# A change to a kernel

A Trainium2 kernel in Tile. Each change is traced through the code before it is run; then its result is given, and at the end why.

## The inputs

From the reference program:

~~~python
D_MODEL = 1024
BATCH = 1
SEQ = 256
DEPTH = 2
N_MIXERS = 2
N_MLA_LAYERS = (DEPTH + 1) // 2
N_DIFF_LAYERS = DEPTH // 2
MLA_NOPE = 128
MLA_ROPE = 64
MLA_V = 128
MLA_HEADS = D_MODEL // MLA_V
MLA_Q_LORA = 384
MLA_KV_LORA = 256
MLA_ROPE_THETA = 10000.0
DIFF_HEAD_DIM = 64
DIFF_HEADS = D_MODEL // (2 * DIFF_HEAD_DIM)
DIFF_ROT_DIM = DIFF_HEAD_DIM // 4
ROPE_THETA = 500000.0
D_FF = 4 * D_MODEL
Q_BLOCK = 128
DEEPNORM_ALPHA = (2 * DEPTH) ** 0.25
DEEPNORM_BETA = (8 * DEPTH) ** -0.25
LN_EPS = 1e-5
RMS_EPS = 1e-6
N_MEM = 256
D_MIX = D_MODEL
XA_HEADS = 4
XA_HEAD_DIM = D_MODEL // 16
D_XA = XA_HEADS * XA_HEAD_DIM
D_TOK = D_MIX - D_XA
CONV_WIDTH = 3
ML_HEADS = 4
ML_HEAD_DIM = D_TOK // ML_HEADS
ML_CHUNK = 64
QK_CONV_WIDTH = 4
D_FF_2 = 256 * int(math.ceil(8 * D_MODEL / 3 / 256))
DEEPNORM_ALPHA_2 = (2.0 * DEPTH) ** 0.25
DEEPNORM_BETA_2 = (8.0 * DEPTH) ** -0.25
N_CONV_LAYERS = (DEPTH + 1) // 2
N_MLSTM_LAYERS = DEPTH // 2
D_IN_CONV = 3 * D_TOK + D_XA
def setup_inputs(seed=0):
    out = dict(first_inputs(seed))
    for name, value in second_inputs(seed + 1).items():
        if name != "x":
            out[name + "_2"] = value
    return out
def setup_inputs(seed=0):
    import zlib
    import numpy as np
    out = dict(_drawn_inputs(seed))
    spreads = {}
    factors = {'mla_q_norm': 8.0,
     'mla_kv_norm': 8.0,
     'diff_lambda_q1': 2.986,
     'diff_lambda_q2': 8.0,
     'diff_subln': 8.0,
     'head_norm_g_2': 8.0}
    for name, (base, spread) in spreads.items():
        noise = np.random.default_rng([zlib.crc32(name.encode()), seed]).standard_normal(out[name].shape)
        drawn = base * np.exp(spread * noise) if base else spread * noise
        out[name] = __import__('jax').numpy.asarray(drawn.astype(out[name].dtype))
    for name, factor in factors.items():
        out[name] = (out[name] * factor).astype(out[name].dtype)
    return out
~~~

## The kernel

This version passes the check below. Parts that the changes do not touch are left out, as marked.

~~~python
import math
from contextlib import ExitStack
import concourse.bass as bass
import concourse.tile as tile
from concourse import mybir
from concourse._compat import with_exitstack
F32 = mybir.dt.float32
F32R = mybir.dt.float32r
BF = mybir.dt.bfloat16
I32 = mybir.dt.int32
AF = mybir.ActivationFunctionType
OP = mybir.AluOpType
AXX = mybir.AxisListType.X
S, D = 256, 1024
ALPHA = 4.0 ** 0.25
LN_EPS, RMS_EPS = 1e-5, 1e-6
LAMBDA_INIT = 0.8 - 0.6 * math.exp(-0.3)
NEG = -1e30
TWO_PI = 2.0 * math.pi
# ... lines 20 to 27 stand in the diff
def two_blocks(ctx, tc, widths, wts, x_tok, pos, cst_in, rows_in, ln_in, out):
    nc = tc.nc
    V, A, G, PE, SP = nc.vector, nc.scalar, nc.gpsimd, nc.tensor, nc.sync
    cst_p = ctx.enter_context(tc.tile_pool(name="cst", bufs=1))
    b8_p = ctx.enter_context(tc.tile_pool(name="b8", bufs=N_B8))
    b4_p = ctx.enter_context(tc.tile_pool(name="b4", bufs=N_B4))
    s2_p = ctx.enter_context(tc.tile_pool(name="s2", bufs=N_S2))
    sm_p = ctx.enter_context(tc.tile_pool(name="sm", bufs=4))
    ps_p = ctx.enter_context(tc.tile_pool(name="ps", bufs=8, space=bass.MemoryType.PSUM))
    ctx.enter_context(tc.manual_schedule())
    def b8(dt=F32):
        return b8_p.tile([128, 2048], dt, name="b8", tag="b8")
    def t4(dt=F32):
        return b4_p.tile([128, 1024], dt, name="b4", tag="b4")
    def s2(dt=F32):
        return s2_p.tile([128, 520], dt, name="s2", tag="s2")
    def bank():
# ... lines 45 to 51 stand in the diff
            self.h, self.lo, self.uses = h, lo, uses
        def view(self, k):
            self.h, self.lo = kn(self.h, k), kn(self.lo, k)
            return self
        def used(self):
            self.uses -= 1
            if self.uses == 0:
                st["live"] -= 1
    def load():
        while st["load"] < len(widths) and len(loaded) < N_RAW:
            n, own = widths[st["load"]]
            r = b8()
            SP.dma_start(r[:, :n], bass.AP(tensor=wts.tensor, offset=wts.offset + st["off"], ap=[[n, 128], [1, n]]))
            loaded.append((r, n, own))
            st["load"] += 1
            st["off"] += 128 * n
    def cut(r, n, h, lo):
        A.activation(h, r[:, :n], AF.Copy)
        V.tensor_tensor(lo, r[:, :n], h, op=OP.subtract)
    def split_next():
        if not loaded or not loaded[0][2] or st["live"] >= st["limit"]:
            return False
        r, n, _ = loaded.pop(0)
        h, lo = b8(F32R)[:, :n], b8(F32R)[:, :n]
        cut(r, n, h, lo)
        st["live"] += 1
# ... lines 78 to 86 stand in the diff
        while not ready:
            load()
            assert split_next(), ("no room", st)
        load()
        w = ready.pop(0)
        assert w.h.shape[1] == n, (w.h.shape, n, st)
        w.uses = uses
        st["next"] += 1
        return w
    def nxt_into(n, h, lo):
        load()
        assert not ready and not loaded[0][2]
        r, m, _ = loaded.pop(0)
        assert m == n
        cut(r, n, h, lo)
        st["next"] += 1
        load()
    due = []
    def defer(n, fn):
        due.append([n, fn])
        return due[-1]
# ... lines 108 to 121 left out
    def flush():
        while due:
            for d in due:
                d[0] -= 1
            for d in [d for d in due if d[0] <= 0]:
                due.remove(d)
                d[1]()
    def kn(t, k):
        return t.rearrange("p (k n) -> p k n", k=k)
# ... lines 131 to 139 left out
    ident = cst[:, C_ID:C_ID + 128]
# ... lines 141 to 147 left out
    X = [t4(), t4()]
# ... lines 149 to 151 left out
        SP.dma_start(rows, bass.AP(tensor=rows_in.tensor, offset=rows_in.offset, ap=[[0, 128], [1, R_HN]]))
    def split(h, lo, src):
        A.activation(h, src, AF.Copy)
        V.tensor_tensor(lo, src, h, op=OP.subtract)
    def mm_ws(o, wh, wl, xh, xl, nk, c0, first=True):
# ... lines 157 to 165 left out
    def rsqrt(y, v, scale, eps, n):
        ve, v2, t = sm(n), sm(n), sm(n)
        V.tensor_scalar(ve, v, scale, eps, op0=OP.mult, op1=OP.add)
        V.tensor_scalar(y.bitcast(I32), ve.bitcast(I32), -0.5, float(0x5F3759DF), op0=OP.mult, op1=OP.add)
        V.tensor_scalar(v2, ve, -0.5, None, op0=OP.mult)
        for _ in range(3):
            if n == 1:
                V.scalar_tensor_tensor(t, y, v2, y, op0=OP.mult, op1=OP.mult)
            else:
                V.tensor_tensor(t, y, y, op=OP.mult)
                V.tensor_tensor(t, t, v2, op=OP.mult)
            V.scalar_tensor_tensor(y, t, 1.5, y, op0=OP.add, op1=OP.mult)
    ln_i = [0]
    def ln_params():
        i = ln_i[0]
        ln_i[0] += 1
        g = b8()
# ... lines 183 to 197 stand in the diff
            V.scalar_tensor_tensor(r[:, c], r[:, c], rs, b[:, c], op0=OP.mult, op1=OP.add)
        return r
    def to_k(y, n, t, xh, xl):
        for c in range(0, n, 4):
            m = min(4, n - c)
            pt = bank().rearrange("p (k n) -> p k n", k=4)[:, :m]
            for k in range(m):
                PE.transpose(pt[:, k], y[:, (c + k) * 128:(c + k + 1) * 128], ident)
            split(xh[:, c:c + m, t * 128:(t + 1) * 128], xl[:, c:c + m, t * 128:(t + 1) * 128], pt)
    class Proj:
# ... lines 208 to 211 left out
        def unit(self, t, w, k0):
# ... lines 213 to 215 left out
                k = k0 + j
                self.seen[t] += 1
                mm_xs([(self.acc[t][n], j * 1024 + n * 512, 512) for n in range(2)], self.ah(k, t), self.al(k, t),
                      w.h, w.lo, self.seen[t] == 1, self.seen[t] == self.nk)
# ... lines 220 to 229 stand in the diff
            if t and late:
                force(late)
            y = layer_norm(X[t], pr.acc[t], res, eps, g, b)
            Y.append(y)
# ... lines 234 to 242 stand in the diff
            if k not in got:
                got[k] = nxt(2048)
            return got[k]
        return [((lambda k=k: get(k)), k) for k in ks]
    def unit_xs(o, c0, n, xh, xl, w, t, k0, k1, nk):
        tb = slice(t * 128, (t + 1) * 128)
        for k in range(k0, k1):
            mm_xs([(o, c0, n)], xh[:, k, tb], xl[:, k, tb], w.h[:, k - k0], w.lo[:, k - k0], k == 0, k == nk - 1)
        w.used()
        tick()
    def unit_ws(o, w, xh, xl, nk, c0):
        mm_ws(o, w.h, w.lo, xh, xl, nk, c0)
        w.used()
        tick()
    def ffn(X, xh, xl, late, npairs, glu, last=False):
        st["limit"] = 6
        def act(hf, a, u):
            if glu:
                sg = s2()[:, :512]
# ... lines 262 to 270 left out
        def head():
            tiles = []
            m = 2 if glu else 4
            for t in range(2):
                if t:
                    force(late)
                for q in range(2):
# ... lines 278 to 287 left out
                    def turn(hf=hf, q=q, t=t, tb=slice(t * 128, (t + 1) * 128)):
                        p2 = kn(bank(), 4)[:, :m]
                        for c in range(m):
                            PE.transpose(p2[:, c], hf[:, c * 128:(c + 1) * 128], ident)
                        for c in range(m // 2):
                            p = m // 2 * q + c
                            if t == 0:
                                H[p] = halves()
                            split(H[p][:, 0, :, tb], H[p][:, 1, :, tb], p2[:, 2 * c:2 * c + 2])
                    defer(2, turn)
        def up(p):
# ... lines 299 to 305 left out
            hf = kn(s2()[:, :512], 2)
            act(hf, pts[0], pts[-1])
            H[p] = halves()
            split(H[p][:, 0], H[p][:, 1], hf)
        pr = None
        head()
        for p in range(2 if glu else 4, npairs):
            up(p)
            if p == 4:
                flush()
            if p >= 4:
                pr = pr or Proj(lambda k, t: H[k // 2][:, 0, k % 2, t * 128:(t + 1) * 128],
                                lambda k, t: H[k // 2][:, 1, k % 2, t * 128:(t + 1) * 128], 2 * npairs)
                w = nxt(2048)
                for t in range(2):
                    pr.unit(t, w, 2 * (p - 4))
        res, eps = (2 * ALPHA, 4 * LN_EPS) if glu else (ALPHA, LN_EPS)
        units = tail_units([2 * p for p in range(npairs - 4, npairs)])
        return finish(pr, units, units, X, res, eps, last)
# ... lines 325 to 333 stand in the diff
        for j in range(2):
            unit_ws(pt[:, j], w, mh, ml, 8, j * 128)
        A.activation(kT, pt, AF.Copy)
        w = nxt(2048).view(8)
        pt = kn(bank(), 2)
        for mb in range(2):
            unit_xs(pt[:, mb], 0, 256, mh, ml, w, mb, 0, 8, 8)
        A.activation(v, pt, AF.Copy)
        MEM.append((kT, v))
    ang = cst_p.tile([128, 2, 40], F32, name="ang")
    cs = cst_p.tile([128, 2, 2, 40], F32, name="cs")
    def reduce_angle(dst, src, turn, period):
# ... lines 346 to 349 left out
        n = s2()[:, :80].rearrange("p (a b) -> p a b", a=2)
        V.tensor_scalar(n, src, 1.0 / period, turn, op0=OP.mult, op1=OP.add)
        V.tensor_scalar(n, n, 12582912.0, None, op0=OP.add)
        V.tensor_scalar(n, n, 12582912.0, None, op0=OP.subtract)
# ... lines 354 to 356 left out
    def rope_tables():
        posf = sm(2)
        V.tensor_copy(posf, posi)
        for t in range(2):
            V.tensor_scalar(ang[:, t], cst[:, C_INVF:C_INVF + 40], posf[:, t:t + 1], None, op0=OP.mult)
        reduce_angle(ang, ang, 0.0, 1024 * TWO_PI)
        for q in range(2):
            an = s2()[:, :80].rearrange("p (a b) -> p a b", a=2)
            reduce_angle(an, ang, 0.25 if q == 0 else 0.0, TWO_PI)
            if q == 0:
                V.tensor_scalar(an, an, math.pi / 2, None, op0=OP.add)
            V.tensor_scalar(an, an, 3.1415925, -3.1415925, op0=OP.min, op1=OP.max)
            A.activation(cs[:, q], an, AF.Sin)
    def rope(dst, src, t, c0, n, heads):
        cos = cs[:, 0, t, None, c0:c0 + n].to_broadcast([128, heads, n])
        sin = cs[:, 1, t, None, c0:c0 + n].to_broadcast([128, heads, n])
        a = s2()[:, :heads * 2 * n].rearrange("p (h q n) -> p h q n", h=heads, q=2)
        b = s2()[:, :heads * 2 * n].rearrange("p (h q n) -> p h q n", h=heads, q=2)
        V.tensor_tensor(a[:, :, 0], src[:, :, 0], cos, op=OP.mult)
        V.tensor_tensor(a[:, :, 1], src[:, :, 1], cos, op=OP.mult)
        V.tensor_tensor(b[:, :, 0], src[:, :, 1], sin, op=OP.mult)
        V.tensor_tensor(b[:, :, 1], src[:, :, 0], sin, op=OP.mult)
        V.tensor_tensor(dst[:, :, 0], a[:, :, 0], b[:, :, 0], op=OP.subtract)
        V.tensor_tensor(dst[:, :, 1], a[:, :, 1], b[:, :, 1], op=OP.add)
    def softmax_parts(banks, scale, sizes):
        n = len(banks)
        mx, ss = sm(n), sm(n)
        for i, s in enumerate(banks):
            V.reduce_max(mx[:, i:i + 1], s, axis=AXX)
        V.tensor_scalar(mx, mx, -scale, None, op0=OP.mult)
        for i, (s, p) in enumerate(zip(banks, sizes)):
            A.activation(p, s, AF.Exp, bias=mx[:, i:i + 1], scale=scale, accum_out=ss[:, i:i + 1])
        V.reciprocal(ss, ss)
        return ss
    def mla(X):
        xh, xl = x0h, x0l
        pq, pk = [bank() for _ in range(2)], [bank() for _ in range(2)]
        def dq_unit(t, w, k):
            tb = slice(t * 128, (t + 1) * 128)
            mm_xs([(pq[t][:, :384], 0, 384), (pk[t][:, :320], 384, 320)], xh[:, k, tb], xl[:, k, tb],
                  w[0], w[1], k == 0, k == 7)
        for k in range(2):
            w = nxt(704)
            for t in range(2):
                dq_unit(t, (w.h, w.lo), k)
                w.used()
# ... lines 403 to 429 stand in the diff
        qpe = kn(qpe[:, :1024], 4)
        def turn_c():
            for c in range(5):
                pt = bank()[:, :256]
                for t in range(2):
                    PE.transpose(pt[:, t * 128:(t + 1) * 128], c_t[t][:, c * 128:(c + 1) * 128], ident)
# ... lines 436 to 448 stand in the diff
            qr = t4()[:, :512]
            def turn_q(qr=qr, t=t):
                p2 = kn(bank(), 4)
                for c in range(4):
                    PE.transpose(p2[:, c], qr[:, c * 128:(c + 1) * 128], ident)
                A.activation(qpe[:, :, t * 128:(t + 1) * 128], p2, AF.Copy)
            unit_xs(pt, 0, 512, ch, cl, w, t, 0, 3, 3)
            rope(qr.rearrange("p (h q n) -> p h q n", h=8, q=2), pt.rearrange("p (h q n) -> p h q n", h=8, q=2),
                 t, 0, 32, 8)
            defer(4, turn_q)
        qn, kk, v = kn(b8(), 8), kn(b8(), 8), kn(b8(), 2)
        for i in range(2):
            w = nxt(1536, 4).view(3)
            for hp in range(2):
                pt = kn(bank(), 2)
                for j in range(2):
                    unit_ws(pt[:, j], w, ch, cl, 3, (2 * hp + j) * 128)
                A.activation(qn[:, 4 * i + 2 * hp:4 * i + 2 * hp + 2], pt, AF.Copy)
        w = nxt(2048, 4).view(2)
        for hp in range(4):
# ... lines 469 to 475 left out
        scale = 192.0 ** -0.5
        oh, ol = kn(b8(F32R), 8), kn(b8(F32R), 8)
        P, T, O = {}, {}, {}
        def scores(h):
            if h >= 8:
                return
            hp, j = divmod(h, 2)
# ... lines 483 to 491 left out
            ss = softmax_parts([sc[:, :128], sc[:, 128:]], scale, [p[:, :128], p[:, 128:]])
# ... lines 493 to 501 left out
        def values(h):
            hp, j = divmod(h, 2)
            if j == 0:
                O[hp] = kn(bank(), 2)
            hc = slice(h * 128, (h + 1) * 128)
# ... lines 507 to 511 left out
        w = nxt(2048).view(2)
        for t in range(2):
            tb = slice(t * 128, (t + 1) * 128)
            pt = [bank(), bank()]
            for k in range(2):
                mm_xs([(pt[n], n * 512, 512) for n in range(2)], ch[:, 3 + k, tb], cl[:, 3 + k, tb],
# ... lines 518 to 520 left out
            for n in range(2):
                A.activation(v[:, t, n * 512:(n + 1) * 512], pt[n], AF.Copy)
            scores(1 + t)
        st["limit"] = 4
        pr = Proj(lambda k, t: oh[:, k, t * 128:(t + 1) * 128], lambda k, t: ol[:, k, t * 128:(t + 1) * 128], 8)
        units = tail_units([0, 2, 4, 6])
        for h in range(8):
            turn_p(h)
            scores(h + 3)
            if h % 2 and h >= 3:
# ... lines 531 to 536 stand in the diff
        lam, pr = sm(4), s2()[:, :128]
        V.tensor_tensor(pr, rows[:, R_LAM:R_LAM + 128], rows[:, R_LAM + 128:R_LAM + 256], op=OP.mult)
        V.reduce_sum(lam[:, 0:2], pr.rearrange("p (a b) -> p a b", a=2), axis=AXX)
        A.activation(lam[:, 0:2], lam[:, 0:2], AF.Exp)
        V.tensor_tensor(lam[:, 2:3], lam[:, 1:2], lam[:, 0:1], op=OP.subtract)
        nlam = sm_p.tile([128, 1], F32, name="nlam", bufs=1)
        V.tensor_scalar(nlam, lam[:, 2:3], LAMBDA_INIT, None, op0=OP.subtract)
        subs = sm_p.tile([128, 1], F32, name="subs", bufs=1)
        V.tensor_scalar(subs, cst[:, C_SUB:C_SUB + 1], 1.0 - LAMBDA_INIT, None, op0=OP.mult)
        qT, kT, v = kn(b8(), 8), kn(b8(), 8), kn(b8(), 2)
        def done(n, t, pt):
            if n >= 4:
                A.activation(v[:, t, (n - 4) * 512:(n - 3) * 512], pt, AF.Copy)
                return
            qs = s2()[:, :512]
            A.activation(qs, pt, AF.Copy)
            hv = qs.rearrange("p (h d) -> p h d", d=64)[:, :, :16].rearrange("p h (q n) -> p h q n", q=2)
            pv = pt.rearrange("p (h d) -> p h d", d=64)[:, :, :16].rearrange("p h (q n) -> p h q n", q=2)
            rope(hv, pv, t, 32, 8, 8)
            def turn():
                p2 = kn(bank(), 4)
                for c in range(4):
                    PE.transpose(p2[:, c], qs[:, c * 128:(c + 1) * 128], ident)
                dst = (qT if n < 2 else kT)[:, 4 * (n % 2):4 * (n % 2) + 4, t * 128:(t + 1) * 128]
                A.activation(dst, p2, AF.Copy)
            defer(2, turn)
        scale = 64.0 ** -0.5
        o = [t4(), t4()]
        P, T, O = {}, {}, {}
        def scores(h):
# ... lines 567 to 577 left out
            ss = softmax_parts([q[:, a:z] for a, z in ((0, 128), (128, 384)) for q in sc], scale,
# ... lines 579 to 591 left out
        def values(h):
# ... lines 593 to 595 left out
            po, aT = O[hg], T[h]
            hc, oc = slice(h * 128, (h + 1) * 128), slice(hh * 128, (hh + 1) * 128)
# ... lines 598 to 602 left out
            for t in range(2):
                sq, ss, rs = s2()[:, :512], sm(4), sm(4)
# ... lines 605 to 617 left out
        tiles = []
# ... lines 619 to 628 left out
        for n in range(2, 6):
            if n == 5:
                flush()
                scores(0)
            pts = [bank(), bank()]
            for i in range(2):
                w = nxt(2048).view(4)
                for t in range(2):
                    unit_xs(pts[t], 0, 512, xh, xl, w, t, 4 * i, 4 * i + 4, 8)
# ... lines 638 to 640 left out
        for h in range(8):
            turn_p(h)
            scores(h + 2)
            values(h)
            if h in (5, 6):
# ... lines 646 to 652 stand in the diff
        return finish(pr, units, units, X, ALPHA, LN_EPS)
    def cross(qT, mem, mix_h, mix_l, first, step):
        kT, v = mem
        scale = 64.0 ** -0.5
        O = {}
        def scores(h):
            hp, j = divmod(h, 2)
            pr = slice(64 * j, 64 * j + 64)
            sb = kn(bank(), 2)
            for t in range(2):
                PE.matmul(sb[:, t], qT[pr, hp, t * 128:(t + 1) * 128], kT[pr, hp], start=True, stop=True)
            mx, ss = sm(2), sm(2)
            V.reduce_max(mx, sb, axis=AXX)
            V.tensor_scalar(mx, mx, -scale, None, op0=OP.mult)
            p = kn(s2()[:, :512], 2)
            for t in range(2):
                A.activation(p[:, t], sb[:, t], AF.Exp, bias=mx[:, t:t + 1], scale=scale, accum_out=ss[:, t:t + 1])
            V.reciprocal(ss, ss)
# ... lines 671 to 673 left out
        def turn(h, p):
            pt = kn(bank(), 2)
            for t in range(2):
                for m in range(2):
                    PE.transpose(pt[:, m, t * 128:(t + 1) * 128], p[:, t, m * 128:(m + 1) * 128], ident)
            pT = kn(s2()[:, :512], 2)
            A.activation(pT, pt, AF.Copy)
            defer(1, lambda: values(h, pT))
        def values(h, pT):
            hp, j = divmod(h, 2)
# ... lines 684 to 692 left out
    def conv_layer(X, xh, xl, late, mem):
        st["limit"] = 5
        mix_h, mix_l = kn(b8(F32R), 8), kn(b8(F32R), 8)
        qT = s2_p.tile([128, 2, 256], F32, name="xq", bufs=1)
        def conv(i, cx, pb):
            ac = kn(s2()[:, :512], 2)
            for j in range(2):
                def cw(q):
                    c = C_CW + 3 * (2 * i + j) + q
                    return cst[:, c:c + 1]
                V.tensor_scalar(ac[:, j], cx[:, j, 2:], cw(2), None, op0=OP.mult)
                V.scalar_tensor_tensor(ac[:, j], cx[:, j, :256], cw(0), ac[:, j], op0=OP.mult, op1=OP.add)
                V.scalar_tensor_tensor(ac[:, j], cx[:, j, 1:257], cw(1), ac[:, j], op0=OP.mult, op1=OP.add)
            V.tensor_tensor(ac, ac, pb, op=OP.mult)
            split(mix_h[:, 2 * i:2 * i + 2], mix_l[:, 2 * i:2 * i + 2], ac)
# ... lines 708 to 711 left out
        tiles = []
        cx0, bT = padded(), kn(s2()[:, :512], 2)
        for t in range(2):
            if t:
                force(late)
            tb = slice(t * 128, (t + 1) * 128)
            p1, p2 = bank(), bank()
            for q in range(4):
# ... lines 720 to 723 left out
                if q == 1:
                    ct = s2()[:, :512]
# ... lines 726 to 729 left out
            def turn(ct=ct, bq=bq, t=t, tb=tb):
                pa, pb = bank(), bank()[:, :256]
                for c in range(2):
                    PE.transpose(pa[:, c * 128:(c + 1) * 128], ct[:, c * 128:(c + 1) * 128], ident)
                    PE.transpose(pa[:, 256 + c * 128:256 + (c + 1) * 128], bq[:, c * 128:(c + 1) * 128], ident)
                    PE.transpose(pb[:, c * 128:(c + 1) * 128], bq[:, 256 + c * 128:256 + (c + 1) * 128], ident)
                V.tensor_copy(cx0[:, :, 2 + t * 128:2 + (t + 1) * 128], kn(pa[:, :256], 2))
                A.activation(bT[:, :, tb], kn(pa[:, 256:], 2), AF.Copy)
                A.activation(qT[:, :, tb], kn(pb, 2), AF.Copy)
                if t:
                    conv(0, cx0, bT)
            defer(1 + t, turn)
        cross(qT, mem, mix_h, mix_l, 2, 2)
        for i in (1, 2):
            pts = []
            for _ in range(3):
                w = nxt(2048).view(8)
                pt = kn(bank(), 2)
                for j in range(2):
                    unit_ws(pt[:, j], w, xh, xl, 8, j * 128)
                pts.append(pt)
            pc, px, pb = pts
            cc, cx = kn(s2()[:, :512], 2), padded()
            A.activation(cc, pc, AF.Copy)
            V.tensor_tensor(cx[:, :, 2:], cc, px, op=OP.mult)
            conv(i, cx, pb)
# ... lines 756 to 782 stand in the diff
            V.tensor_scalar(z, e, 2.0, None, op0=OP.add)
            V.reciprocal(z, z)
            V.tensor_tensor(z, z, e, op=OP.mult)
            V.tensor_tensor(z2, z, z, op=OP.mult)
            V.tensor_scalar(e, z2, 1.0 / 17, None, op0=OP.mult)
            for q in range(15, 1, -2):
                V.scalar_tensor_tensor(e, e, 1.0 / q, z2, op0=OP.add, op1=OP.mult)
# ... lines 790 to 796 stand in the diff
            PE.matmul(pf[:, 1], tri, lf[:, 1], start=True, stop=False)
            PE.matmul(pf[:, 1], ones, lf[:, 0], start=False, stop=True)
            V.tensor_tensor(ga, li, pf, op=OP.subtract)
# ... lines 800 to 823 stand in the diff
                PE.transpose(pm[:, t], mm[:, t, h:h + 1].to_broadcast([128, 128]), ident)
            md = kn(s2()[:, :256], 2)
            V.tensor_tensor(md, pm, maskp[:, None, :].to_broadcast([128, 2, 128]), op=OP.add)
            w = W[h // 2][:, h % 2]
# ... lines 828 to 842 stand in the diff
            if t:
                gates()
# ... lines 845 to 866 stand in the diff
            ps = bank()[:, :384]
            PE.matmul(ps[:, :256], qk[:, 3 + j, :128], qk[:, j], start=True, stop=False)
            PE.matmul(ps[:, :256], qk[pr, 5, :128], qk[pr, 2], start=False, stop=True)
            PE.matmul(ps[:, 256:], qk[:, 3 + j, 128:], qk[:, j, 128:], start=True, stop=False)
            PE.matmul(ps[:, 256:], qk[pr, 5, 128:], qk[pr, 2, 128:], start=False, stop=True)
            sc = s2()[:, :384]
# ... lines 873 to 897 stand in the diff
            for i in range(3):
                w = nxt(2048).view(8)
                pt = kn(bank(), 2)
                for j in range(2):
                    unit_ws(pt[:, j], w, xh, xl, 8, j * 128)
# ... lines 903 to 939 stand in the diff
    s = diff(*s)
    s = ffn(*s, 16, False)
    s = ffn(*s, 11, True)
    s = conv_layer(*s, MEM[0])
# ... lines 944 to 946 left out
    ffn(*s, 11, True, last=True)
    assert st["next"] == len(widths)
def _pack(I):
    import numpy as np
    tiles, kinds = [], []
    def put(w, kt=None, own=True):
        k = w.shape[0] // 128
        kt = kt or k
        for k0 in range(0, k, kt):
            m = min(kt, k - k0)
            tiles.append(w[k0 * 128:(k0 + m) * 128].reshape(m, 128, -1).transpose(1, 0, 2).reshape(128, -1))
            kinds.append(own)
# ... lines 959 to 988 left out
    for n in range(6):
        put(a["diff_w_qkv"][0][:, n * 512:(n + 1) * 512], 4)
    put(a["mem_2"][0].T, own=False)
    for c in (0, 256):
        cols(a["w_kv_mem_2"][1], c)
    put(a["diff_w_o"][0], 2)
# ... lines 995 to 1002 left out
    put(a["w_out_2"][0][768:])
    put(a["w_out_2"][0][:768], 2)
    ffn2(0, 1)
    ffn2(1, 0)
    w = a["w_in_mlstm_2"][0]
# ... lines 1008 to 1013 stand in the diff
            for j in range(2):
                c = base + (2 * hp + j) * 192
                chunks.append(list(range(c, c + 128)))
# ... lines 1017 to 1023 stand in the diff
    ffn2(1, 1)
    widths = [(t.shape[1], own) for t, own in zip(tiles, kinds)]
    flat = np.empty(sum(t.size for t in tiles), np.float32)
    o = 0
    for t in tiles:
# ... lines 1029 to 1074 left out
~~~

## The check

Each version is built for the chip and then run in the instruction-level simulator with its race detector on. The run must end, and the outputs must be finite and agree with the reference within bounds. A version can fail by a data race, a semaphore race, a deadlock, NaN or inf, wrong values, a read of memory that it has not written, or a refusal by the build. The simulator fills memory that was never written with NaN and refuses most reads of bytes that still belong to an earlier tile. Tile gives a tile its slot at its first write; tiles of one tag take their slots in the order in which the code first writes them, while other ready work may be reordered; a deadlock over slots is found when the kernel is built. The race detector takes semaphore waits and drains, with what follows from them, as order. Queue order serves between TensorE's matmuls and transposes, except in the row-tile case below; on another engine it does not order a compute instruction's write after an earlier compute instruction's read, whatever the distance. It also counts as data races, when nothing orders them, two engines on one PSUM bank and 32-partition quadrant, reads included; two matmuls from different row tiles of one tiling mode into one bank and quadrant; and two Pool instructions in which different Q7 cores both read or both write the same 16 partitions, the cores being counted from each operand's start partition. A wait on an engine's compute instruction covers its earlier compute instructions. Most reads of SBUF or PSUM bytes last written under another tensor's name are refused, padding included.

## Change 1, to the kernel above

~~~diff
--- before.py
+++ after.py
@@ -20,8 +20,8 @@
 C_ID, C_MASK, C_MASKP, C_TRI, C_INVF = 0, 128, 256, 384, 512
 C_QN, C_KVN, C_SUB, C_CW, C_QKC = 552, 555, 557, 558, 576
 C_COLS = 576 + 48
-N_B8, N_B4, N_S2, N_RAW = 17, 10, 6, 2
-HOLD = (0, 0)
+N_B8, N_B4, N_S2, N_RAW = 18, 9, 5, 2
+PLAN = {6: ((1, 0, 1, 0), (0, 0, 0, 0)), 5: ((1, 0, 1, 1), (0, 0, 0, 0)), 4: ((1, 0, 1, 1), (1, 0, 0, 0))}
 R_LAM, R_BG, R_HN = 0, 256, 264
 R_COLS = 264 + 768
 @with_exitstack
@@ -45,7 +45,7 @@
         return ps_p.tile([128, 512], F32, name="bank", tag="bank")
     def sm(n=8, dt=F32):
         return sm_p.tile([128, 8], dt, name="sm", tag="sm", bufs=24)[:, :n]
-    st = {"load": 0, "off": 0, "next": 0, "live": 0, "limit": 3, "hold": 0}
+    st = {"load": 0, "off": 0, "next": 0, "live": 0, "limit": 3, "plan": []}
     loaded, ready = [], []
     class Tile:
         def __init__(self, h, lo, uses):
@@ -78,9 +78,7 @@
         ready.append(Tile(h, lo, 0))
         return True
     def pump():
-        if st["hold"] > 0:
-            st["hold"] -= 1
-        else:
+        if st["plan"].pop(0) if st["plan"] else True:
             split_next()
         load()
     def nxt(n, uses=2):
@@ -183,15 +181,14 @@
         SP.dma_start(g, bass.AP(tensor=ln_in.tensor, offset=ln_in.offset + i * 2048, ap=[[0, 128], [1, 2048]]))
         return g[:, :1024], g[:, 1024:]
     def layer_norm(xt, acc, res, eps, g, b):
-        r, su, mean, ss, rs = t4(), sm(2), sm(2), sm(1), sm(1)
+        r, su, mean, ss, rs = t4(), sm(2), sm(1), sm(1), sm(1)
         for n in range(2):
             c = slice(n * 512, n * 512 + 512)
             V.scalar_tensor_tensor(r[:, c], xt[:, c], res, acc[n], op0=OP.mult, op1=OP.add, accum_out=su[:, n:n + 1])
-        V.tensor_scalar(mean[:, 0:1], su[:, 0:1], su[:, 1:2], 1.0 / D, op0=OP.add, op1=OP.mult)
-        V.tensor_scalar(mean[:, 1:2], mean[:, 0:1], -1.0, None, op0=OP.mult)
+        V.tensor_scalar(mean, su[:, 0:1], su[:, 1:2], -1.0 / D, op0=OP.add, op1=OP.mult)
         sq = s2_p.tile([128, 1040], BF, name='sq', tag='s2')[:, :1024]
-        A.activation(sq, r, AF.Square, bias=mean[:, 1:2], accum_out=ss)
-        V.scalar_tensor_tensor(r, r, mean[:, 0:1], g, op0=OP.subtract, op1=OP.mult)
+        A.activation(sq, r, AF.Square, bias=mean, accum_out=ss)
+        V.scalar_tensor_tensor(r, r, mean, g, op0=OP.add, op1=OP.mult)
         rsqrt(rs, ss, 1.0 / D, eps, 1)
         for n in range(2):
             c = slice(n * 512, n * 512 + 512)
@@ -220,10 +217,14 @@
             w.used()
             tick()
     def finish(pr, first, second, X, res, eps, last=False):
-        Y, xh, xl, late = [], None, None, None
+        Y, late = [], None
         g, b = ln_params()
-        if not last:
-            xh, xl = kn(b8(F32R), 8), kn(b8(F32R), 8)
+        st["limit"] = 6
+        new = []
+        def turn(y, t):
+            if not new:
+                new.extend(kn(b8(F32R), 8) for _ in range(2))
+            to_k(y, 8, t, *new)
         for t, units in enumerate((first, second)):
             for w, k in units:
                 pr.unit(t, w() if callable(w) else w, k)
@@ -234,9 +235,9 @@
             if last:
                 SP.dma_start(out[t * 128:(t + 1) * 128], y)
             else:
-                late = defer(3, lambda y=y, t=t: to_k(y, 8, t, xh, xl))
-                st["hold"] = HOLD[t]
-        return Y, xh, xl, late
+                late = defer(3, lambda y=y, t=t: turn(y, t))
+                st["plan"] = list(PLAN[st["limit"]][t])
+        return Y, *(new or (None, None)), late
     def tail_units(ks):
         got = {}
         def get(k):
@@ -325,9 +326,11 @@
     def masked(o, last):
         PE.matmul(o, idb, maskb, start=False, stop=last)
     MEM = []
-    def mem_kv():
+    def mem_load():
         mh, ml = kn(b8(F32R), 8), kn(b8(F32R), 8)
         nxt_into(2048, mh.rearrange("p k n -> p (k n)"), ml.rearrange("p k n -> p (k n)"))
+        return mh, ml
+    def mem_kv(mh, ml):
         kT, v = s2_p.tile([128, 2, 256], F32, name="memk", bufs=2), s2_p.tile([128, 2, 256], F32, name="memv", bufs=2)
         w = nxt(2048).view(8)
         pt = kn(bank(), 2)
@@ -403,27 +406,30 @@
         for i in range(1, 4):
             x_piece(i)
             w = nxt(1408).view(2)
-            if i == 1:
-                rope_tables()
             for t in range(2):
                 for j in range(2):
                     dq_unit(t, (w.h[:, j], w.lo[:, j]), 2 * i + j)
                 w.used()
                 tick()
+        mh, ml = mem_load()
+        split_next()
+        split_next()
         late_loads()
-        c_t = []
+        ss, rs = sm(4), sm(4)
+        c_t = [t4(), t4()]
         for t in range(2):
-            ss, rs, ct = sm(2), sm(2), t4()
-            A.activation(ct[:, :384], pq[t][:, :384], AF.Square, accum_out=ss[:, 0:1])
-            A.activation(ct[:, 384:640], pk[t][:, :256], AF.Square, accum_out=ss[:, 1:2])
-            V.tensor_scalar(ss[:, 0:1], ss[:, 0:1], 256.0 / 384.0, None, op0=OP.mult)
-            rsqrt(rs, ss, 1.0 / 256, RMS_EPS, 2)
-            V.tensor_scalar(ct[:, :384], pq[t][:, :384], rs[:, 0:1], None, op0=OP.mult)
-            V.tensor_scalar(ct[:, 384:640], pk[t][:, :256], rs[:, 1:2], None, op0=OP.mult)
-            ke = ct[:, 640:768].rearrange("p (d q n) -> p d q n", d=2, q=2)
-            rope(ke[:, 0:1], pk[t][:, None, 256:320].rearrange("p h (q n) -> p h q n", q=2), t, 0, 32, 1)
-            V.tensor_copy(ke[:, 1:2], ke[:, 0:1])
-            c_t.append(ct)
+            A.activation(c_t[t][:, :384], pq[t][:, :384], AF.Square, accum_out=ss[:, 2 * t:2 * t + 1], scale=(256.0 / 384.0) ** 0.5)
+            A.activation(c_t[t][:, 384:640], pk[t][:, :256], AF.Square, accum_out=ss[:, 2 * t + 1:2 * t + 2])
+        rsqrt(rs, ss, 1.0 / 256, RMS_EPS, 4)
+        for t in range(2):
+            V.tensor_scalar(c_t[t][:, :384], pq[t][:, :384], rs[:, 2 * t:2 * t + 1], None, op0=OP.mult)
+            V.tensor_scalar(c_t[t][:, 384:640], pk[t][:, :256], rs[:, 2 * t + 1:2 * t + 2], None, op0=OP.mult)
+        def rope_k():
+            rope_tables()
+            for t in range(2):
+                ke = c_t[t][:, 640:768].rearrange("p (d q n) -> p d q n", d=2, q=2)
+                rope(ke[:, 0:1], pk[t][:, None, 256:320].rearrange("p h (q n) -> p h q n", q=2), t, 0, 32, 1)
+                V.tensor_copy(ke[:, 1:2], ke[:, 0:1])
         ch, cl = kn(b8(F32R), 8), kn(b8(F32R), 8)
         qpe = b8()
         kpe = qpe[:, 1024:1280]
@@ -436,13 +442,17 @@
                 gc = cst[:, C_QN + c:C_QN + c + 1]
                 A.activation(ch[:, c], pt, AF.Copy, scale=gc)
                 V.scalar_tensor_tensor(cl[:, c], pt, gc, ch[:, c], op0=OP.mult, op1=OP.subtract)
+            rope_k()
+        def turn_k():
             pt = bank()[:, :256]
             for t in range(2):
                 PE.transpose(pt[:, t * 128:(t + 1) * 128], c_t[t][:, 640:768], ident)
             V.tensor_copy(kpe, pt)
-        d = defer(3, turn_c)
-        mem_kv()
+        d = defer(2, turn_c)
+        defer(6, turn_k)
+        mem_kv(mh, ml)
         force(d)
+        st["limit"] = 4
         w = nxt(1536).view(3)
         for t in range(2):
             pt = bank()
@@ -531,6 +541,8 @@
                 w, k = units[h // 2 - 1]
                 pr.unit(0, w(), k)
             values(h)
+        pump()
+        pump()
         return finish(pr, units[3:], units, X, ALPHA, LN_EPS)
     def diff(X, xh, xl, late):
         st["limit"] = 4
@@ -646,7 +658,7 @@
                 turn_o(0, h - 5)
         defer(2, lambda: turn_o(1, 0))
         defer(3, lambda: turn_o(1, 1))
-        mem_kv()
+        mem_kv(*mem_load())
         flush()
         pr = Proj(lambda k, t: oh[:, k, t * 128:(t + 1) * 128], lambda k, t: ol[:, k, t * 128:(t + 1) * 128], 8)
         units = tail_units([0, 2, 4, 6])
@@ -756,27 +768,25 @@
         flush()
         return mix_out(X, mix_h, mix_l)
     def mix_out(X, mix_h, mix_l):
-        st["limit"] = 4
         pr = Proj(lambda k, t: mix_h[:, k, t * 128:(t + 1) * 128], lambda k, t: mix_l[:, k, t * 128:(t + 1) * 128], 8)
         units = tail_units([6, 0, 2, 4])
         return finish(pr, units, units, X, ALPHA, LN_EPS)
     def mlstm_layer(X, xh, xl, late, mem):
-        st["limit"] = 4
+        st["limit"] = 6
         v = kn(b8()[:, :1544], 2)
         vh = v.rearrange("p t (h d) -> p t h d", h=4)
         G.memset(vh[:, :, :, 192:193], 1.0)
-        def small(n):
-            return s2_p.tile([128, 2, n], F32, name=f"g{st['next']}_{len(names)}", tag=f"g{len(names)}", bufs=1)
-        names = []
-        def col():
-            names.append(0)
-            return small(4)
-        gt = s2_p.tile([128, 2, 8], F32, name="gt", bufs=1)
+        def small(n, name):
+            return s2_p.tile([128, 2, n], F32, name=name, tag=name, bufs=1)
+        gt = small(8, "gt")
         li, fx = gt[:, :, :4], gt[:, :, 4:8]
-        e, z, z2, lf, ga, fs, mm, en = (col() for _ in range(8))
+        e, z, z2, lf, ga, fs, mm, en = (small(4, f"g{i}") for i in range(8))
         mask, maskp = cst[:, C_MASK:C_MASK + 128], cst[:, C_MASKP:C_MASKP + 128]
         tri = cst[:, C_TRI:C_TRI + 128]
         W = [t4().rearrange("p (h n) -> p h n", h=2)[:, :, :384] for _ in range(2)]
+        qT = s2_p.tile([128, 2, 256], F32, name="xq", bufs=1)
+        hn = t4()[:, :768]
+        SP.dma_start(hn, bass.AP(tensor=rows_in.tensor, offset=rows_in.offset + R_HN, ap=[[0, 128], [1, 768]]))
         def gates():
             V.scalar_tensor_tensor(e, fx, -1.0, fx, op0=OP.mult, op1=OP.min)
             A.activation(e, e, AF.Exp)
@@ -790,7 +800,7 @@
             V.scalar_tensor_tensor(e, e, 1.0, z, op0=OP.add, op1=OP.mult)
             V.tensor_scalar(z, fx, 0.0, None, op0=OP.min)
             V.scalar_tensor_tensor(lf, e, -2.0, z, op0=OP.mult, op1=OP.add)
-            defer(2, sums)
+            defer(3, sums)
         def sums():
             pf = bank()[:, :8].rearrange("p (t h) -> p t h", t=2)
             PE.matmul(pf[:, 0], tri, lf[:, 0], start=True, stop=True)
@@ -800,24 +810,22 @@
             V.tensor_copy(fs, pf)
             defer(1, maxima)
         def maxima():
-            for hp in range(2):
-                pa = bank().rearrange("p (h t n) -> p h t n", h=2, t=2)
-                for j in range(2):
-                    for t in range(2):
-                        h = 2 * hp + j
-                        PE.transpose(pa[:, j, t], ga[:, t, h:h + 1].to_broadcast([128, 128]), ident)
-                tmp = s2()[:, :512].rearrange("p (t h n) -> p t h n", t=2, h=2)
-                for t in range(2):
-                    V.tensor_tensor(tmp[:, t], pa[:, :, t], mask[:, None, :].to_broadcast([128, 2, 128]), op=OP.add)
-                    V.reduce_max(mm[:, t, 2 * hp:2 * hp + 2], tmp[:, t], axis=AXX)
-                m0 = sm(2)
-                V.reduce_max(m0, pa[:, :, 0], axis=AXX)
-                V.tensor_tensor(mm[:, 1, 2 * hp:2 * hp + 2], mm[:, 1, 2 * hp:2 * hp + 2], m0, op=OP.max)
-            V.tensor_scalar(mm, mm, 0.0, None, op0=OP.max)
+            pa = bank()[:4, :256]
+            for t in range(2):
+                PE.transpose(pa[:, t * 128:(t + 1) * 128], ga[:, t], ident)
+            gT = s2()[:4, :512]
+            V.tensor_copy(gT[:, :256], pa)
+            V.tensor_tensor_scan(gT[:, 256:], gT[:, :256], gT[:, :256], 0.0, op0=OP.max, op1=OP.max)
+            defer(1, lambda: maxima_t(gT))
+        def maxima_t(gT):
+            pm = bank()[:, :8].rearrange("p (t h) -> p t h", t=2)
+            for t in range(2):
+                PE.transpose(pm[:, t], gT[:, 256 + t * 128:256 + (t + 1) * 128], ident[:4, :4])
+            V.tensor_copy(mm, pm)
             V.tensor_tensor(en, fs, mm, op=OP.add)
             A.activation(en, en, AF.Exp, scale=-1.0)
             for h in range(4):
-                defer(3 + h, lambda h=h: decay(h))
+                defer(1 + h, lambda h=h: decay(h))
         def decay(h):
             pm = kn(bank()[:, :256], 2)
             for t in range(2):
@@ -828,15 +836,15 @@
             A.activation(w[:, :128], md[:, 0], AF.Exp, bias=ga[:, 0, h:h + 1], scale=-1.0)
             A.activation(w[:, 128:256], pm[:, 1], AF.Exp, bias=ga[:, 0, h:h + 1], scale=-1.0)
             A.activation(w[:, 256:], md[:, 1], AF.Exp, bias=ga[:, 1, h:h + 1], scale=-1.0)
-        gv, va = [], []
+        tiles = []
         for t in range(2):
             if t:
                 force(late)
             p = bank()[:, :264]
             for i in range(2):
                 if t == 0:
-                    gv.append(nxt(4 * 264).view(4))
-                unit_xs(p, 0, 264, xh, xl, gv[i], t, 4 * i, 4 * i + 4, 8)
+                    tiles.append(nxt(4 * 264).view(4))
+                unit_xs(p, 0, 264, xh, xl, tiles[i], t, 4 * i, 4 * i + 4, 8)
             V.tensor_tensor(gt[:, t], p[:, 256:264], rows[:, R_BG:R_BG + 8], op=OP.add)
             A.activation(vh[:, t, 2, 128:192], p[:, :64], AF.Copy)
             A.activation(vh[:, t, 3, :192], p[:, 64:256], AF.Copy)
@@ -845,22 +853,28 @@
             p = bank()
             for i in range(2):
                 if t == 0:
-                    va.append(nxt(2048).view(4))
-                unit_xs(p, 0, 512, xh, xl, va[i], t, 4 * i, 4 * i + 4, 8)
+                    tiles.append(nxt(2048).view(4))
+                unit_xs(p, 0, 512, xh, xl, tiles[2 + i], t, 4 * i, 4 * i + 4, 8)
             A.activation(vh[:, t, 0:2, :192], p[:, :384].rearrange("p (h d) -> p h d", h=2), AF.Copy)
             A.activation(vh[:, t, 2, :128], p[:, 384:], AF.Copy)
-        st["limit"] = 3
+            if t == 0:
+                tiles.append(nxt(2048).view(8))
+            p = bank()[:, :256]
+            unit_xs(p, 0, 256, xh, xl, tiles[4], t, 0, 8, 8)
+            qs = s2()[:, :256]
+            A.activation(qs, p, AF.Copy)
+            def turn_q(qs=qs, t=t):
+                p2 = kn(bank()[:, :256], 2)
+                for c in range(2):
+                    PE.transpose(p2[:, c], qs[:, c * 128:(c + 1) * 128], ident)
+                A.activation(qT[:, :, t * 128:(t + 1) * 128], p2, AF.Copy)
+            defer(1, turn_q)
+        st["limit"] = 4
         mix_h, mix_l = kn(b8(F32R), 8), kn(b8(F32R), 8)
-        qT = s2_p.tile([128, 2, 256], F32, name="xq", bufs=1)
-        w = nxt(2048).view(8)
-        pt = kn(bank(), 2)
-        for j in range(2):
-            unit_ws(pt[:, j], w, xh, xl, 8, j * 128)
-        A.activation(qT, pt, AF.Copy)
-        cross(qT, mem, mix_h, mix_l, 1, 2)
+        cross(qT, mem, mix_h, mix_l, 2, 1)
         hs = [t4()[:, :768], t4()[:, :768]]
         scale = 192.0 ** -0.5
-        QK = []
+        QK, DEN, MV, PN = [], [], [], {}
         def head_s(h):
             hp, j = divmod(h, 2)
             qk, pr = QK[hp], slice(64 * j, 64 * j + 64)
@@ -873,25 +887,59 @@
             V.scalar_tensor_tensor(sc, ps, scale, W[hp][:, j], op0=OP.mult, op1=OP.mult)
             defer(1, lambda: head_v(h, sc))
         def head_v(h, sc):
-            pn = kn(bank(), 2)[:, :, :193]
+            hp, j = divmod(h, 2)
+            pn = PN[h] = kn(bank(), 2)[:, :, :193]
             PE.matmul(pn[:, 0], sc[:, :128], vh[:, 0, h], start=True, stop=True)
             PE.matmul(pn[:, 1], sc[:, 128:256], vh[:, 0, h], start=True, stop=False)
             PE.matmul(pn[:, 1], sc[:, 256:], vh[:, 1, h], start=False, stop=True)
-            den, mv, rs = sm(2), sm(4), sm(2)
+            if j == 0:
+                DEN.append(sm(4))
+                MV.append(sm(8))
+            den, mv = DEN[hp][:, 2 * j:2 * j + 2], MV[hp][:, 4 * j:4 * j + 4]
+            bs = sm_p.tile([128, 2, 6], F32, name="bs")
             V.tensor_copy(den, pn[:, :, 192])
+            for t in range(2):
+                V.bn_stats(bs[:, t], pn[:, t, :192])
             V.scalar_tensor_tensor(den, den, -1.0, den, op0=OP.mult, op1=OP.max)
+            V.bn_aggr(mv[:, 0:2], bs[:, 0:1])
             V.tensor_tensor(den, den, en[:, :, h], op=OP.max)
+            V.bn_aggr(mv[:, 2:4], bs[:, 1:2])
+            if j:
+                normalize(hp)
+        def normalize(hp):
+            den = DEN[hp]
+            mv = MV[hp].rearrange("p (c q) -> p c q", q=2)
+            var, rs, nb = sm(4), sm(4), sm(4)
             V.reciprocal(den, den)
-            bs = sm_p.tile([128, 2, 6], F32, name="bs")
-            for t in range(2):
-                hc = hs[t][:, h * 192:(h + 1) * 192]
-                V.tensor_scalar(hc, pn[:, t, :192], den[:, t:t + 1], None, op0=OP.mult)
-                V.bn_stats(bs[:, t], hc)
-                V.bn_aggr(mv[:, 2 * t:2 * t + 2], bs[:, t:t + 1])
-            rsqrt(rs, mv.rearrange("p (t q) -> p t q", t=2)[:, :, 1], 1.0, LN_EPS, 2)
-            for t in range(2):
-                hc = hs[t][:, h * 192:(h + 1) * 192]
-                V.tensor_scalar(hc, hc, mv[:, 2 * t:2 * t + 1], rs[:, t:t + 1], op0=OP.subtract, op1=OP.mult)
+            V.tensor_tensor(var, mv[:, :, 1], den, op=OP.mult)
+            V.tensor_tensor(var, var, den, op=OP.mult)
+            rsqrt(rs, var, 1.0, LN_EPS, 4)
+            V.scalar_tensor_tensor(rs, rs, 0.5, den, op0=OP.mult, op1=OP.mult)
+            V.scalar_tensor_tensor(nb, mv[:, :, 0], -1.0, rs, op0=OP.mult, op1=OP.mult)
+            for t in range(2):
+                for j in range(2):
+                    h, c = 2 * hp + j, 2 * j + t
+                    A.activation(hs[t][:, h * 192:(h + 1) * 192], PN[h][:, t, :192], AF.Identity,
+                                 bias=nb[:, c:c + 1], scale=rs[:, c:c + 1])
+                V.tensor_tensor(hs[t][:, hp * 384:(hp + 1) * 384], hs[t][:, hp * 384:(hp + 1) * 384],
+                                og[:, t, hp * 384:(hp + 1) * 384], op=OP.mult)
+        def turn_h(hp, t):
+            pt = kn(bank(), 4)[:, :3]
+            for c in range(3):
+                PE.transpose(pt[:, c], hs[t][:, (3 * hp + c) * 128:(3 * hp + c + 1) * 128], ident)
+            tb = slice(t * 128, (t + 1) * 128)
+            split(mix_h[:, 3 * hp:3 * hp + 3, tb], mix_l[:, 3 * hp:3 * hp + 3, tb], pt)
+        og = kn(b8()[:, :1536], 2)
+        def gate(t, p, c0, n):
+            A.activation(og[:, t, c0:c0 + n], p, AF.Tanh, scale=0.5)
+            V.scalar_tensor_tensor(og[:, t, c0:c0 + n], og[:, t, c0:c0 + n], 1.0, hn[:, c0:c0 + n], op0=OP.add, op1=OP.mult)
+        po = [bank(), bank()]
+        for i in range(2):
+            w = nxt(2048).view(4)
+            for t in range(2):
+                unit_xs(po[t], 0, 512, xh, xl, w, t, 4 * i, 4 * i + 4, 8)
+        for t in range(2):
+            gate(t, po[t], 0, 512)
         for hp in range(2):
             qk = b8()[:, :1536].rearrange("p (c n) -> p c n", c=6)
             QK.append(qk)
@@ -903,37 +951,32 @@
                 u, ac = kn(s2()[:, :518], 2), kn(s2()[:, :512], 2)
                 G.memset(u[:, :, :3], 0.0)
                 A.activation(u[:, :, 3:], pt, AF.Copy)
-                for j in range(2):
-                    def cw(q):
+                def conv(u=u, ac=ac, pt=pt, i=i, hp=hp, qk=qk):
+                    def cw(j, q):
                         c = C_QKC + 4 * (6 * hp + 2 * i + j) + q
                         return cst[:, c:c + 1]
-                    V.tensor_scalar(ac[:, j], u[:, j, 3:], cw(3), None, op0=OP.mult)
+                    for j in range(2):
+                        A.activation(ac[:, j], pt[:, j], AF.Copy, scale=cw(j, 3))
                     for q in range(3):
-                        V.scalar_tensor_tensor(ac[:, j], u[:, j, q:q + 256], cw(q), ac[:, j], op0=OP.mult, op1=OP.add)
-                A.activation(qk[:, 2 * i:2 * i + 2], ac, AF.Silu)
-            defer(3, lambda hp=hp: head_s(2 * hp))
-            defer(4, lambda hp=hp: head_s(2 * hp + 1))
-        hn = t4()[:, :768]
-        SP.dma_start(hn, bass.AP(tensor=rows_in.tensor, offset=rows_in.offset + R_HN, ap=[[0, 128], [1, 768]]))
-        og = kn(b8()[:, :1536], 2)
-        po = [bank(), bank()]
-        for i in range(2):
-            w = nxt(2048).view(4)
-            for t in range(2):
-                unit_xs(po[t], 0, 512, xh, xl, w, t, 4 * i, 4 * i + 4, 8)
-        for t in range(2):
-            A.activation(og[:, t, :512], po[t], AF.Sigmoid)
+                        for j in range(2):
+                            V.scalar_tensor_tensor(ac[:, j], u[:, j, q:q + 256], cw(j, q), ac[:, j], op0=OP.mult, op1=OP.add)
+                    A.activation(qk[:, 2 * i:2 * i + 2], ac, AF.Silu)
+                conv()
+            if hp == 0:
+                defer(2, lambda: head_s(0))
+                defer(3, lambda: head_s(1))
+                defer(6, lambda: turn_h(0, 0))
+                defer(6, lambda: turn_h(0, 1))
         w = nxt(2048).view(8)
         p3 = kn(bank(), 2)
+        defer(1, lambda: head_s(2))
+        defer(1, lambda: head_s(3))
         for t in range(2):
             unit_xs(p3[:, t], 0, 256, xh, xl, w, t, 0, 8, 8)
-        flush()
         for t in range(2):
-            A.activation(og[:, t, 512:], p3[:, t], AF.Sigmoid)
-            V.tensor_tensor(og[:, t], og[:, t], hn, op=OP.mult)
-        for t in range(2):
-            V.tensor_tensor(hs[t], hs[t], og[:, t], op=OP.mult)
-            to_k(hs[t], 6, t, mix_h, mix_l)
+            gate(t, p3[:, t], 512, 256)
+        defer(2, lambda: turn_h(1, 0))
+        defer(2, lambda: turn_h(1, 1))
         return mix_out(X, mix_h, mix_l)
     s = mla(X)
     s = ffn(*s, 16, False)
@@ -1008,6 +1051,7 @@
     put(np.concatenate([w[:, 1536 + 512:2304], w[:, 3072:3080]], 1), 4)
     put(w[:, 1536:2048], 4)
     cols(w, 3080)
+    put(w[:, 2304:2816], 4)
     chunks = []
     for hp in range(2):
         for base in (0, 768):
@@ -1017,7 +1061,6 @@
             chunks.append([base + (2 * hp + j) * 192 + 128 + d for j in range(2) for d in range(64)])
     for i in range(6):
         put(w[:, chunks[2 * i] + chunks[2 * i + 1]])
-    put(w[:, 2304:2816], 4)
     put(w[:, 2816:3072])
     put(a["w_out_2"][1][768:])
     put(a["w_out_2"][1][:768], 2)
~~~

### Trace

1. The hunks in order.
 - Constants: b8 17 to 18, b4 10 to 9, s2 6 to 5; `HOLD` becomes `PLAN`, popped by `pump`.
 - `layer_norm` keeps a negated mean in `sm(1)`.
 - `finish` sets limit 6 and allocates the xh/xl pair on the first `turn`.
 - `mem_kv` is split into `mem_load` and `mem_kv`.
 - `mla` uses one `rsqrt` of width 4, `rope_k` inside `turn_c`, `turn_k` deferred 6, and extra splits and pumps.
 - `mlstm_layer`: limits 6 then 4; `small` takes a name; qT comes from token-major units; `maxima` works through a scan on four partitions; `head_v` is paired through `DEN`, `MV`, `PN` and `normalize`; `turn_h` is new; `og` is made by `gate` with Tanh; the gate weights `w[:, 2304:2816]` move ahead of the qk weights, and `_pack` matches.

2. Space. The pools move by 8192 - 4096 - 2080 = +2016 bytes per partition. The three big tags take 18·8192 + 9·4096 + 5·2080 = 194720. The printed small tiles (cst 2496, rows 1056, xq 2048, memk and memv 8192, ang and cs 960, gates about 320, sm about 1100) bring it to about 210900 of about 212,800. Lines 131 to 151 are left out and hold further tiles, so the total cannot be formed. This place stays slightly open.

3. Is the sign of the mean right? `mean = (su0 + su1)·(-1/D)`, so Square with that bias gives (r - mean)². `(r + mean)·g`, with op0 add, is the same subtraction. Closed by `op0=OP.add` in the second line.

4. `mla` norms. Square with scale (256/384)^0.5 sums x²·256/384, and the later 1/256 yields 1/384. The columns 2t and 2t+1 match `rs`. `turn_c` fires on tick 2 of the four in `mem_kv`, so `rope_tables` is emitted before `rope(qr...)`. `turn_k` fires on tick 6, inside the two units of the 1536 tile, and reads c_t 640:768, written by `rope_k` at tick 2. `kpe` is then ready before `scores`. These places hold.

5. The b8 slots in `mlstm_layer`. With limit 6: v, xh, xl, 12 for six live splits and 2 raw make 17. Would mix_h and mix_l make 19? `cross(..., 2, 1)` only defers, with first = 2, and its writes come through scores, turn and values. `values(0)` is at tick 4 or later of the og units. By tick 4 both og tiles are used up and limit 4 has stopped new splits, leaving four live: 3 + 8 + 2 = 13. Adding mix 2, og 1 and qk 2 gives 18. It fits exactly, so no deadlock shows here. Lines 671 to 673 are left out, but an earlier `values` would need a defer of 0.

6. `finish`. The new pair is first written at the third tick of t = 1. From six live with the plan 1, 0, 1, the count goes 6, 5, 5. That gives 10 + 2 raw + g + mix 2 + the new pair 2 = 17, at most 18. It fits.

7. Scan. `pa = bank()[:4, :256]` takes transposes of [128, 4]. The scan has initial 0.0 and max, max, so it gives max(0, running max), which the mask, the reduction and the clamp gave before. The transposes back use `ident[:4, :4]`, matching four input partitions. `mm` is then written whole. Sound.

8. Algebra of `normalize`. MV column pairs are c = 2j + t, and `den` uses the same order. var/den² goes to `rsqrt`; `rs = 0.5·rs/den`; nb = -mean·rs. `og = (tanh(x/2) + 1)·hn` is 2·sigmoid·hn, and the 0.5 cancels the 2. The values are right, provided `og` exists when it is read.

9. When is `og` read, and which columns? `normalize(hp)` reads `og[:, t, hp * 384:(hp + 1) * 384]`. For hp = 0 that is 0:384, written by `gate(t, po[t], 0, 512)` before the hp loop. `head_s(0)` falls on tick 2, `head_v(0)` and `head_s(1)` on tick 3, and `head_v(1)` with `normalize(0)` on tick 4 of hp = 1's six ticks. `turn_h(0, ·)` comes on tick 6. Good.

10. For hp = 1 the columns are 384:768. Columns 512:768 come only from `gate(t, p3[:, t], 512, 256)`, after the loop of two `unit_xs`. Before that loop stand `defer(1, lambda: head_s(2))` and `defer(1, lambda: head_s(3))`. Each `unit_xs` ends with `tick()`. The body of `tick` is in lines 108 to 121, left out; `flush` shows the countdown: subtract one, run all at or below 0.
 - Tick 1 (t = 0): `head_s(2)` and `head_s(3)` run, and each ends with `defer(1, lambda: head_v(h, sc))`.
 - Tick 2 (t = 1): `head_v(2)` creates DEN[1]; `head_v(3)` has j = 1 and calls `normalize(1)`.
 - Only then do both `gate(..., 512, 256)` calls come.
 So `normalize(1)` multiplies hs by og 384:768 while 512:768 of that `b8` tile has no writer yet in program order. Dependencies follow the written order, so the later gate becomes a write after that read, not its source. The bytes are unwritten, or last written under an earlier b8 tile.

11. Does another reading of `tick` rescue it? Suppose only one due entry ran per tick. Ticks 1 and 2 run at most `head_s(2)` and `head_s(3)`; `head_v(2)` and `head_v(3)` come at the earliest with the ticks of the `mix_out` units with k0 = 6 and 0. The unit with k0 = 2 then reads `mix_h[:, 3]` for t = 0, which `turn_h(1, 0)` has not written. That is again a read before the write. The all-at-once reading also fits `turn_h(1, ·)` at 2, just before the k0 = 2 unit. Both readings end in the same class.

12. PSUM near the tail: p3, two score banks and two PN banks make five of eight. In `mix_out` the accumulators come after `normalize(1)` has released PN. No wait cycle appears. Identity and Tanh run on ScalarE, and `bn_stats` has one PSUM input. Nothing there is refused.

13. Weighing. The one definite fault is the read of og 512:768 in `normalize(1)`, on any schedule. The unformed SBUF total and slot deadlocks would be met earlier, at build, but nothing printed establishes them. The garbage could surface as NaN, yet the simulator refuses the read first. The forecast is a read of memory not yet written, or still holding another tile's data.

Verdict before the run: it reads memory that it has not written, or goes out of bounds (chance of passing: 4 in 100).

### Result

The version read memory that it had not written, or went out of bounds.

~~~text
RuntimeError: Attempt to read data for sbuf tensor b8_11938 (id: 1257) accessed memory that's potentially conflicting with
  - b8_11873 (line 39, id: 1245)
~~~

## Trying a fix

Step 10 found this fault. Likely b8_11938 (id 1257) is the `og` tile, read by `normalize(1)` at columns 512:768 before `gate` writes them; b8_11873 (id 1245), from line 39, is the earlier tile whose bytes remain there. The repair must place `normalize(1)` after both gates.

~~~diff
--- before.py
+++ after.py
@@ -971,5 +971,5 @@
         p3 = kn(bank(), 2)
         defer(1, lambda: head_s(2))
-        defer(1, lambda: head_s(3))
+        defer(2, lambda: head_s(3))
         for t in range(2):
             unit_xs(p3[:, t], 0, 256, xh, xl, w, t, 0, 8, 8)
~~~

`head_s(3)` now runs on tick 2 and `head_v(3)` with `normalize(1)` on tick 3, after both gates and the k0 = 6 unit. `turn_h(1, ·)` follows on tick 4, before the k0 = 2 unit reads `mix_h[:, 3]`. One PN bank and `v` live slightly longer, within eight banks and 18 b8 slots. The hidden body of `tick`, or another fault behind this one, is the remaining risk. Chance of passing: 82 in 100.

The patched version passed the check.

The run confirms that the patched version passes; it was not run on a chip. It cures the fault: the gates keep their place and `normalize(1)` moves behind them. `head_s(3)` and `head_v(3)` come one unit later. The tick numbers rest on the left-out body of `tick`; the pass fits the reading in which all due entries run. No printed line shows the same slip elsewhere.

## Why change 1 failed

The rule that decides the case comes from the check: most reads of bytes that still belong to an earlier tile are refused, and the read of `og` in `normalize(1)` is one of them. Tile derives dependencies from the written order, so a gate issued after the read cannot be its source. Before the change the product with `og` stood after `flush()` and after both Sigmoid writes of columns 512:768.

The result on a chip would be wrong too (not run): by the code, a third of the head outputs would be scaled by leftover bytes, and no later line recomputes them.

The trace in hindsight. Steps 9 and 10 decided it and hold: `normalize(0)` was cleared, `normalize(1)` was not. Recounted: 194720 bytes for the three big tags, growth of 2016, 17 and 18 `b8` slots in step 5, 17 in step 6, five banks in step 12. Steps 10 and 11 assumed how the left-out `tick` runs entries. The pass of the patched version speaks for running all due entries at once: with one per tick, `turn_h(1, 0)` would still come after the k0 = 2 unit. Step 13 says too much with "on any schedule": under the second reading in step 11, `normalize(1)` comes after both gates, and the early read is that of `mix_h[:, 3]` instead. Step 5 rested on the left-out defers of `cross`, and step 2 could not form its total. Because the message comes from a simulator run, the build had succeeded, which settles the doubts over SBUF space and slot deadlock for the failing version; the pass settles them for the patched version.

To carry over. When a read is moved into a deferred callback, count the ticks to that callback and check that every column it reads has been written earlier in program order, for the last group as well as the first.
